# A change to a kernel

A Trainium2 kernel in Tile. Each change is traced through the code before it is run; then its result is given, and at the end why.

## The inputs

From the reference program:

~~~python
D_MODEL = 4096
BATCH = 1
SEQ = 256
DEPTH = 1
CHUNK = 64
N_LEFT_CHUNKS = 8
BAND = N_LEFT_CHUNKS + 1
A_WIDTH = D_MODEL // 2
A_HEAD_DIM = 128
A_HEADS = A_WIDTH // A_HEAD_DIM
REL_MAX = 128
REL_SIZE = REL_MAX + CHUNK
B_WIDTH = D_MODEL - A_WIDTH
POOL_WINDOWS = (2, 4, 8, 16)
B_GROUPS = len(POOL_WINDOWS)
B_GROUP_DIM = B_WIDTH // B_GROUPS
MIX_WIDTH = A_WIDTH + B_WIDTH
IN_COLS = 4 * A_WIDTH + 2 * B_WIDTH
XA_HEADS = 4
XA_HEAD_DIM = D_MODEL // 16
XA_WIDTH = XA_HEADS * XA_HEAD_DIM
N_MEM = 256
EPS = 1e-6
NEG_INF = -1e30
kernel_name = "hybrid_chunked_attn_multiscale_pool_block"
_drawn_inputs = setup_inputs
def setup_inputs(seed: int = 0) -> dict:
    key = jax.random.key(seed)
    ks = jax.random.split(key, 18)
    f32 = jnp.float32
    def nrm(k, shape, scale):
        return jax.random.normal(k, shape, f32) * scale
    def gain(k, shape):
        return 1.0 + 0.05 * jax.random.normal(k, shape, f32)
    return {
        "x": nrm(ks[0], (BATCH, SEQ, D_MODEL), 1.0),
        "mem": nrm(ks[1], (BATCH, N_MEM, D_MODEL), 1.0),
        "g_mix_pre": gain(ks[2], (DEPTH, D_MODEL)),
        "w_in": nrm(ks[3], (DEPTH, D_MODEL, IN_COLS), D_MODEL ** -0.5),
        "rel_bias": nrm(ks[4], (DEPTH, A_HEADS, REL_SIZE), 0.5),
        "w_pool": nrm(ks[5], (DEPTH, B_GROUPS, B_GROUP_DIM, B_GROUP_DIM), B_GROUP_DIM ** -0.5),
        "pool_scale": gain(ks[6], (DEPTH, B_WIDTH)),
        "w_out": nrm(ks[7], (DEPTH, MIX_WIDTH, D_MODEL), MIX_WIDTH ** -0.5),
        "g_mix_post": gain(ks[8], (DEPTH, D_MODEL)),
        "g_xa_pre": gain(ks[9], (DEPTH, D_MODEL)),
        "g_mem": gain(ks[10], (DEPTH, D_MODEL)),
        "w_xq": nrm(ks[11], (DEPTH, D_MODEL, XA_WIDTH), D_MODEL ** -0.5),
        "w_xk": nrm(ks[12], (DEPTH, D_MODEL, XA_WIDTH), D_MODEL ** -0.5),
        "w_xv": nrm(ks[13], (DEPTH, D_MODEL, XA_WIDTH), D_MODEL ** -0.5),
        "w_xo": nrm(ks[14], (DEPTH, XA_WIDTH, D_MODEL), XA_WIDTH ** -0.5),
        "g_xa_post": gain(ks[15], (DEPTH, D_MODEL)),
    }
def setup_inputs(seed=0):
    import zlib
    import numpy as np
    out = dict(_drawn_inputs(seed))
    spreads = {}
    factors = {}
    for name, (base, spread) in spreads.items():
        noise = np.random.default_rng([zlib.crc32(name.encode()), seed]).standard_normal(out[name].shape)
        drawn = base * np.exp(spread * noise) if base else spread * noise
        out[name] = __import__('jax').numpy.asarray(drawn.astype(out[name].dtype))
    for name, factor in factors.items():
        out[name] = (out[name] * factor).astype(out[name].dtype)
    return out
~~~

## The kernel

This version passes the check below. Parts that the changes do not touch are left out, as marked.

~~~python
from contextlib import ExitStack
import numpy as np
import concourse.bass as bass
import concourse.tile as tile
from concourse import mybir
from concourse._compat import with_exitstack
from concourse.masks import make_identity
F32 = mybir.dt.float32
F32R = mybir.dt.float32r
AF = mybir.ActivationFunctionType
OP = mybir.AluOpType
AX = mybir.AxisListType
P = 128
S = 256
D = 4096
KT = D // P
NH = 16
HD = 128
XH = 4
XHD = 256
CHUNK = 64
REL_MAX = 128
EPS = 1e-6
SUB = 1024
WINDOWS = (2, 4, 8, 16)
NEG_INF = -1e30
G_MIX_PRE, G_MIX_POST, G_XA_PRE, G_MEM, G_XA_POST = 0, 32, 64, 96, 128
POOL_SCALE = 160
INV_COUNT = 176
NVEC = INV_COUNT + 4 * 16
XO_HEAD = 6
TAIL = 8
PAIRS = ([p for g in range(4) for p in (("A", g), ("B", g))] + [("U", g) for g in range(4)]
         + [("O", m) for m in range(4)])
DIRECT = (("A", 0), ("O", 0))
FAST = {"in": (2, 4, 6, 8, 10, 12, 14), "out": (2, 4, 6, 8, 10, 12, 14)}
QUADS = KT // 2
POOL_AT = {7: 0, 9: 2}
def stage_of(pair):
    return "first" if pair == ("A", 0) else "out" if pair[0] == "O" else "in"
def fast_quads(pair):
    if pair in DIRECT:
        return ()
    f = FAST[stage_of(pair)]
    return tuple(c for c in f if c > 7) if pair == ("B", 0) else f
def plain_late(pair):
    return pair[0] == "O" or pair == ("B", 0)
def strips(pair):
    kind, j = pair
    a, b = {"A": (32, 48), "B": (0, 16), "U": (64, 80), "O": (0, 4)}[kind]
    w = 8 if kind == "O" else 4
    return [[o + w * j + c for c in range(4)] for o in (a, b)]
def plan():
    def cols(kind, c):
        return [[(kind, c, 8 * s + i) for i in range(8)] for s in range(KT // 8)]
    def strip(kind, g, k):
        return [(kind, g, k), (kind, g, k + 1)]
    def pool(g, c):
        return [[("pool", g, c + j, i) for j in range(2) for i in range(4)]]
    subs, meta = [], []
    def put(new):
        subs.extend(new)
        meta.extend([None] * len(new))
    for i, pair in enumerate(PAIRS):
        kind = "out" if pair[0] == "O" else "in"
        n1, n2 = strips(pair)
        for o in range(QUADS):
            if o in POOL_AT and i and PAIRS[i - 1][0] == "U":
                put(pool(PAIRS[i - 1][1], POOL_AT[o]))
            for half in range(2):
                subs.append([(kind, c, 2 * o + half) for c in n1 + n2])
                meta.append((pair, o, half))
    for k in range(0, KT, 2):
        put([[("xk", k)], [("xk", k + 1)], strip("xv", 0, k)])
# ... lines 75 to 85 left out
def stream_order():
    return plan()[0]
@with_exitstack
def block_kernel(ctx: ExitStack, tc: tile.TileContext, x, mem, ws, relb, vecs, out):
# ... lines 90 to 92 left out
    WB = 5
    RAWB = 4
    MB = 6
    const = ctx.enter_context(tc.tile_pool(name="const", bufs=1))
    wpool = ctx.enter_context(tc.tile_pool(name="wpool", bufs=1))
    com = ctx.enter_context(tc.tile_pool(name="com", bufs=1))
    scratch = ctx.enter_context(tc.tile_pool(name="scratch", bufs=1, space=bass.MemoryType.DRAM))
    psum = ctx.enter_context(tc.tile_pool(name="psum", bufs=1, space=bass.MemoryType.PSUM))
# ... lines 101 to 103 left out
    def bank(name):
        tag = free_banks.pop(0)
        t = psum.tile([P, 512], F32, tag=tag, name=name)
        owner[id(t)] = (tag, t)
        return t
    def done(t):
        free_banks.append(owner.pop(id(t))[0])
    def buf(tag, shape, name, dtype=F32, bufs=1):
        return com.tile(shape, dtype, tag=tag, name=name, bufs=bufs)
    tasks, firsts = {}, {}
    def at(i, f, *a):
        tasks.setdefault(i, []).append((f, a))
    def first_at(i, f, *a):
        firsts.setdefault(i, []).append((f, a))
    def pairs(ap):
        return ap.rearrange("p (a b) -> p a b", b=S)
    def tiles(ap):
        return ap.rearrange("p (a b) -> p a b", b=P)
    def tok(t):
        return slice(t * P, t * P + P)
    V, A, T_ = nc.vector, nc.scalar, nc.tensor
    tt = buf("T", [P, 1536], "tt")
    ev = {k: buf(f"e_{k}", [P, 512], f"e_{k}") for k in ("t", "u2", "u3", "c")}
    raws, Hs, Ls = {}, {}, {}
    held = {}
    def load_sub(s, cuts=1):
        if s < n:
            raws[s] = wpool.tile([P, SUB], F32, tag="raw", name="raw", bufs=RAWB)
            w = SUB // cuts
            for j in range(cuts):
                nc.sync.dma_start(raws[s][:, j * w:j * w + w], ws[s][:, j * w:j * w + w])
    def piece(src, cuts=1, to=None):
        w = src.shape[1]
        if to:
            h, l = to()
        else:
            h = wpool.tile([P, SUB], F32R, tag="wh", name="wh", bufs=WB)[:, :w]
            l = wpool.tile([P, SUB], F32R, tag="wl", name="wl", bufs=WB)[:, :w]
        for j in range(cuts):
            c = slice(j * w // cuts, (j + 1) * w // cuts)
            A.copy(h[:, c], src[:, c])
            V.tensor_sub(l[:, c], src[:, c], h[:, c].bitcast(F32))
        return h, l
    def fast(s):
        m = meta[s]
        return m[1] in fast_quads(m[0])
    def split_sub(s, cuts=1):
        Hs[s], Ls[s] = piece(raws.pop(s), cuts, held.get(s))
        load_sub(s + RAWB)
    def quad_sums(s):
        r1, r2 = raws[s], raws[s + 1]
        V.tensor_sub(tt[:, 0:512], r2[:, 512:], r1[:, 512:])
        V.tensor_sub(r1[:, 512:], r1[:, 512:], r1[:, :512])
    def quad_split(s):
        r1, r2 = raws.pop(s), raws.pop(s + 1)
        w = Hs[s] = {}
        w["b2"] = piece(r2)
        w["b1"] = piece(r1)
        t2 = tt[:, 512:1024]
        V.tensor_sub(t2, r2[:, 512:], r1[:, 512:])
        V.tensor_sub(tt[:, 1024:1536], r2[:, :512], t2)
        load_sub(s + RAWB)
        load_sub(s + RAWB + 1)
    def quad_rest(s):
        Hs[s]["t3"] = piece(tt[:, 0:1024])
        Hs[s]["t4"] = piece(tt[:, 1024:1536])
    jobs = {}
    for s in range(n):
        m = meta[s]
        wide = m and m[0] not in DIRECT
        if wide and fast(s):
            if m[2] == 0:
                for j, f in enumerate((quad_sums, quad_split, quad_rest)):
                    jobs.setdefault(s - 3 + j, []).append((f, (s,)))
        else:
            i = s - (2 if wide and m[1] > fast_quads(m[0])[0] else 3)
            jobs.setdefault(i, []).append((split_sub, (s, 1 if s else 2)))
    def split_act(dst, src, g):
        A.activation(dst[0], src, AF.Copy, scale=g)
        V.scalar_tensor_tensor(dst[1], src, g, dst[0].bitcast(F32), op0=OP.mult, op1=OP.subtract)
    def split_copy(h, l, src):
        A.copy(h, src)
        V.tensor_sub(l, src, h.bitcast(F32))
    class Rms:
        def __init__(self, name, acc, sqs, dg, R):
            self.name, self.acc, self.sqs, self.dg, self.R = name, acc, sqs, dg, R
            self.fresh, self.sq, self.i = True, None, 0
        def square(self, src):
            if self.fresh:
                A.activation(pairs(self.acc), src, AF.Square)
                self.fresh = False
            else:
                self.sq = pairs(self.sqs[self.i % 2])[:, :src.shape[1], :]
                self.i += 1
                A.activation(self.sq, src, AF.Square)
        def add(self):
            if self.sq is not None:
                a = pairs(self.acc)
                V.tensor_add(a, a, self.sq)
                self.sq = None
        def sums(self):
            self.p = bank("ms")
            src = pairs(self.acc)
            for t in range(2):
                for j in range(2):
                    T_.matmul(self.p[:, t:t + 1], src[:, j, tok(t)], ones[:, 0:1], start=t + j == 0, stop=j == 1,
                              skip_group_check=True)
        def root(self, src=None):
            v = const.tile([P, 2], F32, name=f"v_{self.name}")
            V.tensor_scalar(v, self.p[:, 0:2] if src is None else src, 1.0 / D, EPS, op0=OP.mult, op1=OP.add)
            if src is None:
                done(self.p)
            self.r = const.tile([P, 2], F32, name=f"r_{self.name}")
            nc.gpsimd.tensor_tensor(out=self.r, in0=v, in1=half, op=OP.pow)
            if self.dg is not None:
                V.tensor_mul(tiles(self.dg), ident[:, None, :].to_broadcast([P, 2, P]),
                             self.r[:, :, None].to_broadcast([P, 2, P]))
        def spread(self):
            self.q = bank("mr")
            T_.matmul(self.q[:, :S], ones, self.dg, start=True, stop=True)
        def keep(self):
            A.copy(self.R, self.q[:, :S])
            done(self.q)
        def all_at(self, i):
            at(i, self.sums)
            first_at(i + 1, self.root)
            if self.dg is not None:
                at(i + 2, self.spread)
                first_at(i + 3, self.keep)
    def mm_cols(acc, H, L, kk, X, first, last):
        w = slice(kk * P, kk * P + P)
        T_.matmul(acc, H[:, w], X, start=first, stop=last, skip_group_check=True)
        T_.matmul(acc[:, :S], L[:, w], X[:, :S], start=False, stop=last, skip_group_check=True)
    def mm_block(acc, xs, w, first, last):
        T_.matmul(acc, xs[0], w[0], start=first, stop=False)
        T_.matmul(acc, xs[1], w[0], start=False, stop=False)
        T_.matmul(acc, xs[0], w[1], start=False, stop=last)
    def mm_tokens(accs, H, L, w, X, first, last):
        for t in range(2):
            mm_block(accs[t], (X[:, tok(t)], X[:, S + t * P:S + t * P + P]), (H[:, w], L[:, w]), first, last)
    def gather(acc, dst, t):
        A.copy(t, acc[:, S:])
        V.tensor_add(dst, acc[:, :S], t)
        done(acc)
    accs = {}
    where = {}
    slot, first_slot, end_slot = {}, {}, {}
    for i, s in enumerate(subs):
        if meta[i]:
            slot[meta[i]] = i
            first_slot.setdefault(meta[i][0], i)
            end_slot[meta[i][0]] = i + 1
            continue
        for t in s:
            where.setdefault(t[:-1], {})[t[-1]] = i
    def begin(*key):
        return min(where[key].values())
    def end(*key):
        return max(where[key].values())
    HOME = {}
    APART = "in", 14
    for stage, units, homes in (
            ("in", (6, 7), (("Fb1", (0, 1, 3, 5)), ("Fb2", (7, 9)), ("Fa1", (2, 4, 6, 11, 13)),
                            ("Fa2", (8, 10, 12, 15, 14)))),
            ("out", (4, 8), (("Fb1", (0, 1, 2, 4)), ("Fb2", (3, 5, 7)), ("Fa1", (6, 8, 9, 10, 11)),
                             ("Fa2", (12, 13, 14, 15))))):
        for tag, cs in homes:
            o = 0
            for c in cs:
                HOME[stage, c] = tag, o, units[c in FAST[stage] and (stage, c) != APART]
                o += HOME[stage, c][2]
    for c in range(QUADS):
        HOME["first", c] = f"Fa{1 + c // 8}", 4 * (c % 8), 4
    forms = {tag: buf(tag, [P, 256 * u], tag, dtype=F32R)
             for tag, u in (("Fa1", 33), ("Fa2", 33), ("Fb1", 24), ("Fb2", 12))}
    PLACE = {
        "in": ("A12", "A22", "S4", "S1", "S2", "S3", "A11"),
        "out": ("A11", "A21", "A12", "A22", "S4", "S1", "S2", "S3"),
    }
    extra = {}
    def block(stage, c):
        tag, o, u = HOME[stage, c]
        f = forms[tag][:, 256 * o:256 * (o + u)]
        return tiles(f[:, :u * P]), tiles(f[:, u * P:])
    def unit(pair, c, half, name):
        stage = stage_of(pair)
        h, l = block(stage, c)
        if stage != "first" and c in FAST[stage]:
            if name in ("X1", "X2"):
                name = f"A{name[1]}{half + 1}"
            if stage == "in" and (name == "A21" or name == "A11" and (stage, c) == APART):
                return extra[c, name]
            u = PLACE[stage].index(name)
        else:
            u = ("X1", "X2", "D").index(name) + (3 if stage == "in" else 2) * half
        return h[:, u, :], l[:, u, :]
    def sums_of(a11, a21, a12, a22, dst):
        V.tensor_add(dst[:, 1, :], a21, a22)
        V.tensor_sub(dst[:, 2, :], dst[:, 1, :], a11)
        V.tensor_sub(dst[:, 3, :], a11, a21)
        V.tensor_sub(dst[:, 0, :], a12, dst[:, 2, :])
    def products(pair, o, half):
        if pair in DIRECT:
            return (("c11", "X1", 0), ("c21", "X2", 0), ("c12", "X1", 1), ("c22", "X2", 1))
        if o in fast_quads(pair):
            if half == 0:
                return (("P2", "A12", ("b2", 0)), ("P3", "S4", ("b2", 1)), ("P1", "A11", ("b1", 0)),
                        ("P5", "S1", ("b1", 1)))
            return ("P7", "S3", ("t3", 0)), ("P6", "S2", ("t3", 1)), ("P4", "A22", ("t4", 0))
        if plain_late(pair):
            return ("P2", "X1", 0), ("P4", "X2", 0), ("P3", "X1", 1), ("Q", "X2", 1)
        return ("P2", "X1", 0), ("P4", "X2", 0), ("P3", "D", 1), ("P5", "X2", 1)
    left = {}
    for pair in PAIRS:
        for o in range(QUADS):
            for half in range(2):
                for k, _, _ in products(pair, o, half):
                    left[pair, k] = left.get((pair, k), 0) + 1
    open_banks = {}
    def mm_pair(i):
        pair, o, half = meta[i]
        if fast(i):
            w = Hs.pop(i - 1) if half else Hs[i]
        else:
            w = Hs.pop(i), Ls.pop(i)
        for k, xname, wn in products(pair, o, half):
            key = pair, k
            start = key not in open_banks
            if start:
                open_banks[key] = bank(k)
            left[key] -= 1
            if fast(i):
# ... lines 336 to 339 left out
            c = slice(512 * wn, 512 * wn + 512)
            mm_block(open_banks[key], unit(pair, o, half, xname), (h[:, c], l[:, c]), start, left[key] == 0)
    def take(pair, k):
        assert left[pair, k] == 0
        b = open_banks.pop((pair, k))
        done(b)
        return b
    def result(pair):
        names = ("t", "u3", "u2", "c") if plain_late(pair) else ("t", "c", "u2", "u3")
        return dict(zip(("c11", "c21", "c12", "c22"), (ev[k] for k in names)))
    def early(pair):
        t, u2, u3, c = ev["t"], ev["u2"], ev["u3"], ev["c"]
        A.copy(t, take(pair, "P1"))
        V.tensor_add(u2, t, take(pair, "P6"))
        V.tensor_add(u3, u2, take(pair, "P7"))
        if plain_late(pair):
            p5 = take(pair, "P5")
            V.tensor_add(u2, u2, p5)
            V.tensor_add(c, u3, p5)
    def late1(pair):
        r, t, u2, u3, c = result(pair), ev["t"], ev["u2"], ev["u3"], ev["c"]
        if pair in DIRECT:
            for j, k in enumerate(("c11", "c21")):
                A.activation(r[k], take(pair, k), AF.Copy, scale=rx.r[:, j:j + 1] if pair == ("A", 0) else 1.0)
            return
        V.tensor_add(t, t, take(pair, "P2"))
        V.tensor_add(r["c21"], u3, take(pair, "P4"))
    def late2(pair):
        r, t, u2, u3, c = result(pair), ev["t"], ev["u2"], ev["u3"], ev["c"]
        if pair in DIRECT:
            for j, k in enumerate(("c12", "c22")):
                A.activation(r[k], take(pair, k), AF.Copy, scale=rx.r[:, j:j + 1] if pair == ("A", 0) else 1.0)
        elif plain_late(pair):
# ... lines 373 to 379 left out
    def turn(pair, k, dst, scale=1.0):
        src, p = result(pair)[k], bank("tn")
        for c in range(4):
            T_.transpose(p[:, c * P:(c + 1) * P], src[:, c * P:(c + 1) * P], ident)
        if scale == 1.0:
            A.copy(dst, tiles(p))
        else:
            A.activation(dst, tiles(p), AF.Copy, scale=scale)
        done(p)
    def gate(pair, k):
        g, th = result(pair)[k], hd["x7"][:, 512:]
        A.activation(th, g, AF.Tanh, scale=0.5)
        V.scalar_tensor_tensor(g, th, 1.0, g, op0=OP.add, op1=OP.mult)
    for pair in PAIRS:
        if pair not in DIRECT:
            at(slot[pair, fast_quads(pair)[-1], 1] + 1, early, pair)
        e = end_slot[pair]
        at(e, late1, pair)
        at(e + 1, late2, pair)
    xch = {}
    hd = {"x7": buf("X7", [P, 1024], "x7"), "x6": buf("X6", [P, 1024], "x6")}
    rx = Rms("x", ev["t"], (ev["u2"], ev["u3"]), hd["x7"][:, 0:256], hd["x7"][:, 256:512])
    def load_x(c, key, eng=None):
        xch[key, c] = pairs(tt[:, 512 * (c % 3):512 * (c % 3) + 512])
        (eng or nc.sync).dma_start(xch[key, c], x[c])
    def x_prep(c):
        h, l = block("first", c)
        for j in range(2):
            k = 2 * c + j
            split_act((h[:, 2 * j:2 * j + 2, :], l[:, 2 * j:2 * j + 2, :]), tiles(xch[0, c][:, j, :]),
                      gv[:, G_MIX_PRE + k:G_MIX_PRE + k + 1])
    def x_stat(c):
        rx.square(xch.pop((0, c)))
        rx.add()
    rx.all_at(KT // 2 - 1)
    def x_forms(c):
        src = xch.pop((1, c))
        ft = tiles(hd["ft"][c % 2])
        R = tiles(rx.R)
        spots = ((6, 8), (0, 2)) if c in FAST["in"] else ((0, 2), (3, 5))
        for j in range(2):
            k = 2 * c + j
            a, b = spots[j]
            V.scalar_tensor_tensor(ft[:, a:b, :], tiles(src[:, j, :]), gv[:, G_MIX_PRE + k:G_MIX_PRE + k + 1], R,
                                   op0=OP.mult, op1=OP.mult)
        if c in FAST["in"]:
            sums_of(ft[:, 6, :], ft[:, 7, :], ft[:, 0, :], ft[:, 1, :], ft[:, 2:6, :])
        else:
            q = ft[:, :6, :].rearrange("p (k f) b -> p k f b", f=3)
            V.tensor_sub(q[:, :, 2, :], q[:, :, 0, :], q[:, :, 1, :])
    def x_split(c):
        ft = tiles(hd["ft"][c % 2])
        h, l = block("in", c)
        split_copy(h, l, ft[:, :h.shape[1], :])
        if ("in", c) == APART:
            e = hd["x5"][:, 0, 256:512]
            extra[c, "A11"] = e[:, :P], e[:, P:]
            split_copy(*extra[c, "A11"], ft[:, 6, :])
        if c in FAST["in"] and c not in fast_quads(("B", 0)):
            j = FAST["in"].index(c)
            e = hd["extra"][:, 256 * j:256 * j + 256]
            extra[c, "A21"] = e[:, :P], e[:, P:]
            split_copy(*extra[c, "A21"], ft[:, 7, :])
    def x_buffers():
        hd["ft"] = [buf(tag, [P, 1024], "ft") for tag in ("X2", "X3")]
        hd["extra"] = buf("X4", [P, 1024], "extra", dtype=F32R)
        hd["x5"] = buf("X5", [P, 2, 512], "x5", dtype=F32R)
    first = KT // 2 + 3
    at(first - 3, x_buffers)
    for c in range(QUADS):
        i = first + (3 * c) // 2
        at(i - 3, load_x, c, 1)
        first_at(i, x_forms, c)
    for c in range(QUADS):
        first_at(first + (3 * c) // 2 + 1, x_split, c)
    def a_gates(hg):
        gate(("A", hg), "c12")
        gate(("A", hg), "c22")
    def a_keep(hg):
        r = result(("A", hg))
        if hg == 0:
            vs = buf("X0", [P, 1024], "vs", dtype=F32R)
            hd["vs"] = vs[:, :512], vs[:, 512:]
            hd["sg"] = buf("X1", [P, 4, S], "sg")
        split_copy(*hd["vs"], r["c11"])
        A.copy(hd["x6"][:, :512], r["c21"])
    def a_turn(hg, t):
        turn(("A", hg), ("c12", "c22")[t], hd["sg"][:, :, tok(t)], 0.5)
    def b_turn(hg, j):
        if hg == 0:
            hd["qk"[j]] = buf(("X2", "X3")[j], [P, 4, S], "qk"[j])
        for t in range(2):
            turn(("B", hg), f"c{t + 1}{j + 1}", hd["qk"[j]][:, :, tok(t)])
    def head_bias(h):
        nc.sync.dma_start(hd["x6"][:, 512:896], relb[h])
    def head_qk_split(h):
        if "hl" not in hd:
            hd["hl"] = buf("X4", [P, 2, 512], "ahl", dtype=F32R)
            hd["ql"] = hd["x5"][:, 0, :256]
        d, q = hd["hl"], hd["ql"]
        split_copy(d[:, 0, :S], d[:, 0, S:], hd["k"][:, h % 4, :])
        split_copy(q[:, :P], q[:, P:], hd["q"][:, h % 4, P:])
    def mm3(o, w, wl, x, xl, start, stop):
        T_.matmul(o, w, x, start=start, stop=False, skip_group_check=True)
        T_.matmul(o, w, xl, start=False, stop=False, skip_group_check=True)
        T_.matmul(o, wl, x, start=False, stop=stop, skip_group_check=True)
    def head_scores(h):
        p, d, q = bank("sc"), hd["hl"], hd["ql"]
        T_.matmul(p[:, 0:P], hd["q"][:, h % 4, 0:P], hd["k"][:, h % 4, 0:P], start=True, stop=False,
                  skip_group_check=True)
        mm3(p[:, P:384], q[:, :P], q[:, P:], d[:, 0, :S], d[:, 0, S:], False, True)
        hd["s", h] = p
    parts = (slice(0, P), slice(P, 384))
    def head_max(h):
        e, p = hd["x7"][:, :384], hd.pop(("s", h))
        V.scalar_tensor_tensor(e, p[:, :384], HD ** -0.5, hd["x6"][:, 512:896], op0=OP.mult, op1=OP.add)
        done(p)
        st = buf("st", [P, 8], "st", bufs=2)
        for t, c in enumerate(parts):
            V.reduce_max(st[:, t:t + 1], e[:, c], axis=AX.X)
        V.tensor_scalar(st[:, 2:4], st[:, 0:2], -1.0, None, op0=OP.mult)
        hd["p", h] = e, st
    def head_exp(h):
        e, st = hd["p", h]
        for t, c in enumerate(parts):
            A.activation(e[:, c], e[:, c], AF.Exp, bias=st[:, 2 + t:3 + t], accum_out=st[:, 4 + t:5 + t])
    def head_soft(h):
        e, st = hd.pop(("p", h))
        V.reciprocal(st[:, 6:8], st[:, 4:6])
        for t, c in enumerate(parts):
            A.activation(e[:, c], e[:, c], AF.Copy, scale=st[:, 6 + t:7 + t])
        hd["p", h] = e
    def head_turn(h):
        p, e = bank("pt"), hd.pop(("p", h))
        for j in range(3):
            T_.transpose(p[:, j * P:(j + 1) * P], e[:, j * P:(j + 1) * P], ident)
        hd["pt", h] = p
    def head_turned(h):
        p = hd.pop(("pt", h))
        A.copy(hd["x7"][:, 128:512], p[:, :384])
        done(p)
    def head_pt_split(h):
        split_copy(hd["hl"][:, 1, :S], hd["hl"][:, 1, S:], hd["x7"][:, 128:384])
    def head_att(h):
        p, vs, d = bank("at"), hd["vs"], hd["hl"]
        c = slice((h % 4) * P, (h % 4) * P + P)
        mm3(p[:, :S], vs[0][:, c], vs[1][:, c], d[:, 1, :S], d[:, 1, S:], True, False)
        T_.matmul(p[:, P:S], hd["x6"][:, c], hd["x7"][:, 384:512], start=False, stop=True, skip_group_check=True)
        hd["at", h] = p
    yd = scratch.tile([QUADS, P, 2, S], F32, name="yd")
    def head_y(h):
        p = hd.pop(("at", h))
        y = hd["sg"][:, h % 4, :]
        V.tensor_mul(y, p[:, :S], y)
        done(p)
    def y_store(kt, src, j):
        nc.sync.dma_start(yd[kt // 2][:, kt % 2, :], hd[src][:, j, :])
    for hg in range(4):
        e = end_slot["A", hg]
        at(e + (3 if hg else 11), a_gates, hg)
        at(e + (6 if hg else 13), a_keep, hg)
        for t in range(2):
            at(e + (10 if hg else 13) + 2 * t, a_turn, hg, t)
        e = end_slot["B", hg]
        at(e + 2, b_turn, hg, 0)
        at(e + 3, b_turn, hg, 1)
        for j in range(4):
            h, o = 4 * hg + j, e + 6 + 7 * j
            at(o - 3, head_bias, h)
            at(o - 2, head_qk_split, h)
            at(o, head_scores, h)
            first_at(o + 1, head_max, h)
            at(o + 2, head_exp, h)
            first_at(o + 3, head_soft, h)
            at(o + 5, head_turn, h)
            first_at(o + 6, head_turned, h)
            at(o + 6, head_pt_split, h)
            at(o + 9, head_att, h)
            at(o + 10, head_y, h)
            at(o + 12, y_store, h, "sg", j)
    pg = {}
    def pool_u(g):
        if g == 0:
            for k, tag in (("u", "X2"), ("w", "X3")):
                pg[k] = buf(tag, [P, 4, S + 16], k)
                V.memset(pg[k][:, :, 0:16], 0.0)
            pg["d"] = [hd["hl"], None]
        for t in range(2):
            turn(("U", g), f"c{t + 1}1", pg["u"][:, :, 16 + t * P:16 + t * P + P])
    def pool_sum(g, b, j):
        step, o = 1 << j, 2 * (1 - j % 2)
        src = pg["w"][:, o:o + 2, :] if j else pg["u"][:, 2 * b:2 * b + 2, :]
        o = 2 * (j % 2)
        V.tensor_add(pg["w"][:, o:o + 2, 16:], src[:, :, 16:], src[:, :, 16 - step:S + 16 - step])
    def pool_d(g, b):
        u = pg["u"][:, 2 * b:2 * b + 2, :]
        o = 2 * (g % 2)
        w = pg["w"][:, o:o + 2, :]
        f = buf("f", [P, 2, 16], "f")
        ic = gv[:, INV_COUNT + 16 * g:INV_COUNT + 16 * g + 16][:, None, :].to_broadcast([P, 2, 16])
        V.tensor_mul(f, w[:, :, 16:32], ic)
        d = w[:, :, 16:]
        V.scalar_tensor_tensor(d, d, 1.0 / WINDOWS[g], u[:, :, 16:], op0=OP.mult, op1=OP.subtract)
        V.tensor_sub(d[:, :, 0:16], f, u[:, :, 16:32])
        if b and g in (0, 3):
            pg["d"][1] = buf("X5" if g else "X0", [P, 2, 512], "d1", dtype=F32R)
        hl = pg["d"][b]
        A.copy(hl[:, :, :S], d)
    def pool_rest(g, b):
        hl, o = pg["d"][b], 2 * (g % 2)
        V.tensor_sub(hl[:, :, S:], pg["w"][:, o:o + 2, 16:], hl[:, :, :S].bitcast(F32))
    def pool_turn(g, t):
        turn(("U", g), ("c12", "c22")[t], hd["sg"][:, :, tok(t)], 0.5)
    def pool_y(g, c):
        p = accs.pop(("pool", g, c))
        for j in range(2):
            y = hd["sg"][:, c + j, :]
            k = POOL_SCALE + 4 * g + c + j
            V.scalar_tensor_tensor(y, p[:, j * S:j * S + S], gv[:, k:k + 1], y, op0=OP.mult, op1=OP.mult)
        done(p)
    for g in range(4):
        e = end_slot["U", g]
        at(e + 2, pool_u, g)
        for b in range(2):
            i = e + 3 + 4 * b
            for j in range(g + 1):
                at(i + j // 2, pool_sum, g, b, j)
            at(i + 2, pool_d, g, b)
            at(i + 3, pool_rest, g, b)
            at(e + 3 + 2 * b, gate, ("U", g), ("c12", "c22")[b])
# ... lines 610 to 615 left out
    def load_y(c):
        if c < 4 and c % 2 == 0:
            hd["yin", c // 2] = buf(("X0", "X6")[c // 2], [P, 2, 2, S], "yin")
        ych[c] = hd["yin", c % 4 // 2][:, c % 2, :, :]
        nc.sync.dma_start(ych[c], yd[c])
    def y_sums(c):
        u = ych[c].rearrange("p a (t b) -> p (a t) b", b=P)
        ych[c] = [u]
        if c in FAST["out"]:
            t = tiles(tt[:, 512 * (c // 2 % 2):512 * (c // 2 % 2) + 512])
            sums_of(u[:, 0, :], u[:, 1, :], u[:, 2, :], u[:, 3, :], t)
            ych[c].append(t)
    def y_round(c):
        for j, t in enumerate(ych[c]):
            A.copy(block("out", c)[0][:, 4 * j:4 * j + 4, :], t)
    def y_rest(c):
        h, l = block("out", c)
        for j, t in enumerate(ych.pop(c)):
            V.tensor_sub(l[:, 4 * j:4 * j + 4, :], t, h[:, 4 * j:4 * j + 4, :].bitcast(F32))
    for c in range(QUADS):
# ... lines 636 to 641 left out
    ssq = const.tile([P, 2, 8], F32, name="ssq")
    def x2(k, m=1):
        return x2t[k // 4][:, k % 4:k % 4 + m, :]
    def o_turn(m, s):
        if m == 0 and s == 0:
            x2t.extend(buf(f"X{j}", [P, 4, S], f"x2_{j}") for j in range(8))
        for t in range(2):
            turn(("O", m), f"c{t + 1}{s + 1}", x2t[2 * m + s][:, :, tok(t)])
    def o_sq(m, s):
        for t in range(2):
            b = result(("O", m))[f"c{t + 1}{s + 1}"]
            A.activation(b, b, AF.Square, accum_out=ssq[:, t, 2 * m + s:2 * m + s + 1])
# ... lines 654 to 658 left out
    e_out = end_slot["O", 3] - 1
    ry = Rms("y", None, None, tt[:, 768:1024], ev["c"][:, 0:256])
    def y_root():
        s = const.tile([P, 2], F32, name="s_y")
        V.reduce_sum(s, ssq, axis=AX.X)
        ry.root(s)
# ... lines 665 to 668 left out
    def late_buffers():
        lc = late["lc"] = buf("Fb1", [P, 6144], "lc")
        late["k"] = [pairs(lc[:, 1024 * j:1024 * j + 1024]) for j in range(2)]
        late["v"] = [pairs(lc[:, 2048 + 1024 * j:2048 + 1024 * j + 1024]) for j in range(2)]
        late["qe"] = pairs(lc[:, 4096:5120]).rearrange("p (a b) c -> p a (b c)", b=2)
        late["xt"] = [lc[:, 5120 + 512 * j:5120 + 512 * j + 512] for j in range(2)]
        rm.acc, rm.sqs = lc[:, 3072:3584], (lc[:, 3584:4096], lc[:, 4096:4608])
        late["m"] = buf("Fb2", [P, MB, 512], "mhl", dtype=F32R)
    mch, mHL = {}, {}
    rm = Rms("m", None, None, None, None)
    count = [0]
    def load_m(c, j):
        if j and c % 4 > 1:
            mch[c] = pairs(ev[("u2", "u3")[c % 2]])
        else:
            mch[c] = late["v"][j][:, 2 * (c % 2):2 * (c % 2) + 2, :]
        nc.sync.dma_start(mch[c], mem[c])
    def m_prep(kt, stat):
        mHL[kt] = late["m"][:, count[0] % MB, :]
        count[0] += 1
        split_act((mHL[kt][:, :S], mHL[kt][:, S:]), mch[kt // 2][:, kt % 2, :], gv[:, G_MEM + kt:G_MEM + kt + 1])
        if kt % 2:
            c = mch.pop(kt // 2)
            if stat:
                rm.square(c)
    def m_pass(slots, home, stat=False):
        for kt, i, j in slots:
            if kt % 2 == 0:
                at(j, load_m, kt // 2, home)
            at(i, m_prep, kt, stat)
            if stat and kt % 2:
                at(i + 1, rm.add)
    uses = sorted(where["xk",].items())
    at(uses[0][1] - 8, late_buffers)
    m_pass([(k, i - 3, i - 6) for k, i in uses], 0, True)
    rm.all_at(uses[-1][1])
    m_pass([(k, i - 2, i - 6) for k, i in sorted(where["xv", 1].items())], 1)
    kv = {}
    def xk_keep(j):
        a = accs["xk",][j]
        kv["kt"] = late["xt"][j % 2]
        A.activation(kv["kt"], a, AF.Copy, scale=rm.r[:, j // 2:j // 2 + 1])
        done(a)
    def xk_turn(j):
        t, s = divmod(j, 2)
        p = bank("kp")
        for c in range(4):
            T_.transpose(p[:, c * P:(c + 1) * P], kv["kt"][:, c * P:(c + 1) * P], ident)
        A.copy(late["k"][s][:, :, tok(t)], tiles(p))
        done(p)
    def xv_keep(s):
        for t, a in enumerate(accs.pop(("xv", s))):
            A.activation(late["v"][s][:, 2 * t:2 * t + 2, :], pairs(a), AF.Copy, scale=rm.r[:, t:t + 1])
            done(a)
# ... lines 723 to 729 left out
    def h2HL(k):
        return h2[k // 16][:, k % 16, :]
    def load_x2(c):
        t = late["k"][c // 2 % 2]
        for j in range(2):
            x2c[c + j] = t[:, 2 * j:2 * j + 2, :]
            nc.sync.dma_start(x2c[c + j], x[c + j])
    def x2_sum(c):
        if c == 0:
            for j in range(2):
                h2[j] = buf(f"Fa{j + 1}", [P, 16, 512], "h2HL", dtype=F32R)
        for k in (2 * c, 2 * c + 1):
            V.scalar_tensor_tensor(x2(k)[:, 0, :], x2(k)[:, 0, :], gv[:, G_MIX_POST + k:G_MIX_POST + k + 1], ry.R,
                                   op0=OP.mult, op1=OP.mult)
        V.tensor_add(x2(2 * c, 2), x2(2 * c, 2), x2c.pop(c))
    def x2_split(c):
        r2.square(x2(2 * c, 2))
        for k in (2 * c, 2 * c + 1):
            split_act((h2HL(k)[:, :S], h2HL(k)[:, S:]), x2(k)[:, 0, :], gv[:, G_XA_PRE + k:G_XA_PRE + k + 1])
        r2.add()
# ... lines 750 to 759 left out
    def scaled(key, dst, R):
        s = tt[:, 512:768]
        gather(accs.pop(key), s, tt[:, 0:256])
        V.tensor_mul(dst, s, R.R)
    def xq_keep(c):
        scaled(("xq", c), late["qe"][:, 0, (c % 2) * S:(c % 2) * S + S], r2)
    sc = XHD ** -0.5
    def xa_scores(h):
        p, q, k = bank("xs"), pairs(late["qe"][:, 0, :]), late["k"][h // 2]
        for i in range(2):
            for j in range(2):
                T_.matmul(p[:, i * S:(i + 1) * S], q[:, j, i * P:(i + 1) * P], k[:, 2 * (h % 2) + j, :],
                          start=j == 0, stop=j == 1)
        xa["s", h] = p
    def xa_max(h):
        xa["st"] = buf("st", [P, 8], "xst", bufs=2)
        V.reduce_max(xa["st"][:, 0:2], pairs(xa["s", h]), axis=AX.X)
        V.tensor_scalar(xa["st"][:, 2:4], xa["st"][:, 0:2], -sc, None, op0=OP.mult)
    def xa_exp(h):
        p, e, st = xa.pop(("s", h)), pairs(late["qe"][:, 1, :]), xa["st"]
        for i in range(2):
            A.activation(e[:, i, :], p[:, i * S:(i + 1) * S], AF.Exp, bias=st[:, 2 + i:3 + i], scale=sc,
                         accum_out=st[:, 4 + i:5 + i])
        done(p)
        xa["e", h] = e, st
    def xa_soft(h):
        e, st = xa.pop(("e", h))
        V.reciprocal(st[:, 6:8], st[:, 4:6])
        for i in range(2):
            V.tensor_scalar(e[:, i, :], e[:, i, :], st[:, 6 + i:7 + i], None, op0=OP.mult)
        xa["p", h] = e
    def xa_turn(h):
        p, e = bank("xt"), xa.pop(("p", h))
        for j in range(2):
            for i in range(2):
                T_.transpose(p[:, j * S + i * P:j * S + (i + 1) * P], e[:, i, j * P:(j + 1) * P], ident)
        xa["pt", h] = p
    def xa_turned(h):
        t, p = pairs(late["xt"][h % 2]), xa.pop(("pt", h))
        A.copy(t, pairs(p))
        done(p)
        xa["pt", h] = t
    def xa_att(h):
        p, t = bank("xat"), xa.pop(("pt", h))
        for d in range(2):
            for j in range(2):
                v = late["v"][h // 2][:, 2 * j + h % 2, d * P:(d + 1) * P]
                T_.matmul(p[:, d * S:(d + 1) * S], v, t[:, j, :], start=j == 0, stop=j == 1)
        xa["at", h] = p
    def xa_out(h):
        if h == 0:
            xa["o"] = buf("Fa2", [P, 16, 512], "xoHL", dtype=F32R)
        a = xa.pop(("at", h))
        p, o = pairs(a), xa["o"][:, 2 * h:2 * h + 2, :]
        A.copy(o[:, :, :S], p)
        V.tensor_sub(o[:, :, S:], p, o[:, :, :S].bitcast(F32))
        done(a)
# ... lines 817 to 836 left out
    for h in (2, 3):
        at(e + 2, xa_att, h)
        first_at(e + 3, xa_out, h)
    rz = Rms("z", tt[:, 1024:1536], (ev["u2"], ev["u3"]), None, None)
    y2 = {}
    def xo_keep(c):
        if c == 0:
            y2["y"] = buf("Fa1", [P, KT, S], "y2")
        gather(accs.pop(("xo", c)), y2["y"][:, c, :], tt[:, 256 * (c % 2):256 * (c % 2) + 256])
    def xo_sq(c):
        rz.square(y2["y"][:, c:c + 2, :])
    def xo_add(c):
        rz.add()
        for k in (c, c + 1):
            V.tensor_scalar(y2["y"][:, k, :], y2["y"][:, k, :], gv[:, G_XA_POST + k:G_XA_POST + k + 1], None,
                            op0=OP.mult)
    first_tail = KT - TAIL
# ... lines 854 to 859 left out
    def hold_upper(j):
        r = xa["o"][:, 8 + 4 * j:12 + 4 * j, :].rearrange("p a b -> p (a b)")
        return r[:, :SUB], r[:, SUB:]
    def hold_forms():
        r = buf("Fb2", [P, 2, SUB], "wtail", dtype=F32R)
        return r[:, 0, :], r[:, 1, :]
    for j in range(2):
# ... lines 867 to 869 left out
    zs = const.tile([P, 2, 2], F32, name="zs")
    def tail_base():
        rz.sums()
        z["base"] = const.tile([P, 2], F32, name="z_base")
        V.tensor_scalar(z["base"], rz.p[:, 0:2], 1.0 / D, EPS, op0=OP.mult, op1=OP.add)
        done(rz.p)
    def tail_stat(t, j):
        A.activation(ev["u2"], accs["xo", j, t] if t and j else ev["tc"[j]], AF.Square, accum_out=zs[:, t, j:j + 1])
        b = z["b"] = z["base"][:, t:t + 1] if j == 0 else z["b"]
        v = const.tile([P, 1], F32, name=f"v_z{t}{j}")
        V.tensor_scalar(v, zs[:, t, j:j + 1], 1.0 / D, b, op0=OP.mult, op1=OP.add)
        z["b"] = v
    def tail_root(t):
        r = z["r", t] = const.tile([P, 1], F32, name=f"r_z{t}")
        nc.gpsimd.tensor_tensor(out=r, in0=z["b"], in1=half[:, 0:1], op=OP.pow)
        V.tensor_scalar(tt[:, 768:896], ident, r[:, 0:1], None, op0=OP.mult)
    def tail_spread(t):
        z["q", t] = bank("mr")
        T_.matmul(z["q", t][:, :P], ones, tt[:, 768:896], start=True, stop=True)
    def tail_copy(t, j):
        a = accs.pop(("xo", j, t))
        A.copy(ev["tc"[j]], a)
        done(a)
    def tail_turn(t, j):
        p = z["p", j] = bank("tn")
        for c in range(4):
            T_.transpose(p[:, c * P:(c + 1) * P], ev["tc"[j]][:, c * P:(c + 1) * P], ident)
    def tail_gain(t, j):
        p = z.pop(("p", j))
        for c in range(4):
            k = first_tail + 4 * j + c
            V.tensor_scalar(y2["y"][:, k, tok(t)], p[:, c * P:(c + 1) * P], gv[:, G_XA_POST + k:G_XA_POST + k + 1],
                            None, op0=OP.mult)
        done(p)
    def tail_scale(t, a, b):
        y = y2["y"][:, a:b, tok(t)]
        V.tensor_mul(y, y, z["q", t][:, :P][:, None, :].to_broadcast([P, b - a, P]))
        if b == (first_tail if t else KT):
            done(z["q", t])
    def tail_out(t, eng, a, b):
        y = y2["y"][:, a:b, tok(t)]
        eng.tensor_add(y, y, x2(a, b - a)[:, :, tok(t)])
        (nc.scalar if t and eng is nc.gpsimd else nc.sync).dma_start(out[:, a:b, tok(t)], y)
    def tail_last(j):
        a, e = accs.pop(("xo", j, 1), None), ev["tc"[j]]
        A.activation(e, e if a is None else a, AF.Copy, scale=z["r", 1])
        if a is not None:
            done(a)
    def tail_end(j):
        p = z.pop(("p", j))
        a = first_tail + 4 * j
        for c in range(4):
            V.scalar_tensor_tensor(y2["y"][:, a + c, tok(1)], p[:, c * P:(c + 1) * P],
                                   gv[:, G_XA_POST + a + c:G_XA_POST + a + c + 1], x2(a + c)[:, 0, tok(1)],
                                   op0=OP.mult, op1=OP.add)
        done(p)
        nc.sync.dma_start(out[:, a:a + 4, tok(1)], y2["y"][:, a:a + 4, tok(1)])
# ... lines 927 to 962 left out
    def mm_tail(i):
        t = int(i >= n)
        s = i - t * TAIL
        j, k = divmod(s - (n - TAIL), TAIL // 2)
        if k == 0:
            accs["xo", j, t] = bank("xo")
        for kk in range(2):
            X, w = xa["o"][:, 2 * k + kk, :], slice(512 * kk, 512 * kk + 512)
            mm_block(accs["xo", j, t], (X[:, tok(t)], X[:, S + t * P:S + t * P + P]), (Hs[s][:, w], Ls[s][:, w]),
                     k + kk == 0, k == TAIL // 2 - 1 and kk == 1)
    def mm_pool(key, H, L, kk, kt):
        c = key[2]
        if c % 2 == 0 and kt == 0:
            accs[key] = bank("pool")
        acc = accs["pool", key[1], c - c % 2][:, S * (c % 2):S * (c % 2) + S]
        X, w = pg["d"][kt // 2][:, kt % 2, :], slice(kk * P, kk * P + P)
        for j, (a, b) in enumerate(((H, X[:, :S]), (H, X[:, S:]), (L, X[:, :S]))):
            T_.matmul(acc, a[:, w], b, start=kt + j == 0, stop=kt == 3 and j == 2, skip_group_check=True)
    def mm(i):
# ... lines 982 to 985 left out
        H, L = Hs.pop(i), Ls.pop(i)
        for kk, t in enumerate(subs[i]):
# ... lines 988 to 999 left out
            else:
                if kind == "xq":
                    X = h2HL(kt)
                else:
                    X = xa["o"][:, kt, :]
                mm_cols(accs[key], H, L, kk, X, first, last)
    gv = const.tile([P, NVEC], F32, name="gv")
# ... lines 1007 to 1013 left out
    ident = const.tile([P, P], F32, name="ident")
    make_identity(nc, ident)
    ones = const.tile([P, P], F32, name="ones")
    V.memset(ones, 1.0)
    half = const.tile([P, 2], F32, name="half")
    V.memset(half, -0.5)
    A.activation(const.tile([P, 2], F32, name="warm"), half, AF.Exp)
# ... lines 1021 to 1044 left out
    def cols(a):
        return np.ascontiguousarray(a.reshape(a.shape[0] // P, P, -1))
# ... lines 1047 to 1051 left out
    tiles = {"in": w_in, "out": w_out, "xq": w_xq, "xo": w_xo}
# ... lines 1053 to 1070 left out
def bias_tiles(rel_bias):
    def tile_of(q0, nk):
        q, k = q0 + np.arange(P)[:, None], np.arange(nk)[None, :]
        b = rel_bias[0][:, np.clip(q - k, -(CHUNK - 1), REL_MAX) + CHUNK - 1]
        return np.where((k // CHUNK <= q // CHUNK)[None], b, np.float32(NEG_INF))
    return np.ascontiguousarray(np.concatenate([tile_of(0, P), tile_of(P, S)], axis=2).astype(np.float32))
def kernel(**inputs):
# ... lines 1078 to 1080 left out
    def tokens(a):
        t = a[0].T.reshape(KT // 2, 2, P, S)
        return np.ascontiguousarray(t.transpose(0, 2, 1, 3))
# ... lines 1084 to 1098 left out
    args = [nc.dram_tensor(k, a.shape, mybir.dt.from_np(a.dtype), kind="ExternalInput").ap() for k, a in arrays.items()]
    args.append(nc.dram_tensor("out_dram", (P, KT, S), F32, kind="ExternalOutput").ap())
# ... lines 1101 to 1106 left out
~~~

## The check

Each version is built for the chip and then run in the instruction-level simulator with its race detector on. The run must end, and the outputs must be finite and agree with the reference within bounds. A version can fail by a data race, a semaphore race, a deadlock, NaN or inf, wrong values, a read of memory that it has not written, or a refusal by the build. The simulator fills memory that was never written with NaN and refuses most reads of bytes that still belong to an earlier tile. Tile gives a tile its slot at its first write; tiles of one tag take their slots in the order in which the code first writes them, while other ready work may be reordered; a deadlock over slots is found when the kernel is built.

## Change 1, to the kernel above

~~~diff
--- before.py
+++ after.py
@@ -42,7 +42,11 @@
     if pair in DIRECT:
         return ()
     f = FAST[stage_of(pair)]
-    return tuple(c for c in f if c > 7) if pair == ("B", 0) else f
+    if pair == ("B", 0):
+        return tuple(c for c in f if c > 7)
+    if pair in (("U", 1), ("U", 2), ("U", 3)):
+        return tuple(c for c in f if c != 6)
+    return f
 def plain_late(pair):
     return pair[0] == "O" or pair == ("B", 0)
 def strips(pair):
@@ -262,6 +266,8 @@
         return max(where[key].values())
     HOME = {}
     APART = "in", 14
+    EXTRA = {(2, "A21"): ("X4", 0), (4, "A21"): ("X4", 1), (6, "A21"): ("X5", 0), (6, "D1"): ("X5", 1),
+             (14, "A11"): ("X5", 2)}
     for stage, units, homes in (
             ("in", (6, 7), (("Fb1", (0, 1, 3, 5)), ("Fb2", (7, 9)), ("Fa1", (2, 4, 6, 11, 13)),
                             ("Fa2", (8, 10, 12, 15, 14)))),
@@ -291,7 +297,9 @@
         if stage != "first" and c in FAST[stage]:
             if name in ("X1", "X2"):
                 name = f"A{name[1]}{half + 1}"
-            if stage == "in" and (name == "A21" or name == "A11" and (stage, c) == APART):
+            if name == "D":
+                name = ("S3", "D1")[half]
+            if (c, name) in extra:
                 return extra[c, name]
             u = PLACE[stage].index(name)
         else:
@@ -431,19 +439,18 @@
         ft = tiles(hd["ft"][c % 2])
         h, l = block("in", c)
         split_copy(h, l, ft[:, :h.shape[1], :])
-        if ("in", c) == APART:
-            e = hd["x5"][:, 0, 256:512]
-            extra[c, "A11"] = e[:, :P], e[:, P:]
-            split_copy(*extra[c, "A11"], ft[:, 6, :])
-        if c in FAST["in"] and c not in fast_quads(("B", 0)):
-            j = FAST["in"].index(c)
-            e = hd["extra"][:, 256 * j:256 * j + 256]
-            extra[c, "A21"] = e[:, :P], e[:, P:]
-            split_copy(*extra[c, "A21"], ft[:, 7, :])
+        for k, (name, u) in enumerate((("A21", 7), ("A11", 6), ("D1", 2))):
+            if (c, name) in EXTRA:
+                tag, o = EXTRA[c, name]
+                e = hd[tag][:, 256 * o:256 * o + 256]
+                extra[c, name] = e[:, :P], e[:, P:]
+                if name == "D1":
+                    V.tensor_sub(ft[:, u, :], ft[:, 0, :], ft[:, 1, :])
+                split_copy(*extra[c, name], ft[:, u, :])
     def x_buffers():
         hd["ft"] = [buf(tag, [P, 1024], "ft") for tag in ("X2", "X3")]
-        hd["extra"] = buf("X4", [P, 1024], "extra", dtype=F32R)
-        hd["x5"] = buf("X5", [P, 2, 512], "x5", dtype=F32R)
+        for tag in ("X4", "X5"):
+            hd[tag] = buf(tag, [P, 1024], f"extra{tag[1]}", dtype=F32R)
     first = KT // 2 + 3
     at(first - 3, x_buffers)
     for c in range(QUADS):
@@ -458,11 +465,10 @@
     def a_keep(hg):
         r = result(("A", hg))
         if hg == 0:
-            vs = buf("X0", [P, 1024], "vs", dtype=F32R)
-            hd["vs"] = vs[:, :512], vs[:, 512:]
+            hd["v"] = buf("X0", [P, 1024], "v")[:, :512], hd["x6"][:, :512]
             hd["sg"] = buf("X1", [P, 4, S], "sg")
-        split_copy(*hd["vs"], r["c11"])
-        A.copy(hd["x6"][:, :512], r["c21"])
+        for t in range(2):
+            A.copy(hd["v"][t], r[f"c{t + 1}1"])
     def a_turn(hg, t):
         turn(("A", hg), ("c12", "c22")[t], hd["sg"][:, :, tok(t)], 0.5)
     def b_turn(hg, j):
@@ -472,22 +478,10 @@
             turn(("B", hg), f"c{t + 1}{j + 1}", hd["qk"[j]][:, :, tok(t)])
     def head_bias(h):
         nc.sync.dma_start(hd["x6"][:, 512:896], relb[h])
-    def head_qk_split(h):
-        if "hl" not in hd:
-            hd["hl"] = buf("X4", [P, 2, 512], "ahl", dtype=F32R)
-            hd["ql"] = hd["x5"][:, 0, :256]
-        d, q = hd["hl"], hd["ql"]
-        split_copy(d[:, 0, :S], d[:, 0, S:], hd["k"][:, h % 4, :])
-        split_copy(q[:, :P], q[:, P:], hd["q"][:, h % 4, P:])
-    def mm3(o, w, wl, x, xl, start, stop):
-        T_.matmul(o, w, x, start=start, stop=False, skip_group_check=True)
-        T_.matmul(o, w, xl, start=False, stop=False, skip_group_check=True)
-        T_.matmul(o, wl, x, start=False, stop=stop, skip_group_check=True)
     def head_scores(h):
-        p, d, q = bank("sc"), hd["hl"], hd["ql"]
-        T_.matmul(p[:, 0:P], hd["q"][:, h % 4, 0:P], hd["k"][:, h % 4, 0:P], start=True, stop=False,
-                  skip_group_check=True)
-        mm3(p[:, P:384], q[:, :P], q[:, P:], d[:, 0, :S], d[:, 0, S:], False, True)
+        p, q, k = bank("sc"), hd["q"][:, h % 4, :], hd["k"][:, h % 4, :]
+        T_.matmul(p[:, 0:P], q[:, 0:P], k[:, 0:P], start=True, stop=False, skip_group_check=True)
+        T_.matmul(p[:, P:384], q[:, P:], k, start=False, stop=True, skip_group_check=True)
         hd["s", h] = p
     parts = (slice(0, P), slice(P, 384))
     def head_max(h):
@@ -516,15 +510,15 @@
         hd["pt", h] = p
     def head_turned(h):
         p = hd.pop(("pt", h))
-        A.copy(hd["x7"][:, 128:512], p[:, :384])
+        if h == 0:
+            hd["t"] = hd["x7"][:, 512:896]
+        A.copy(hd["t"], p[:, :384])
         done(p)
-    def head_pt_split(h):
-        split_copy(hd["hl"][:, 1, :S], hd["hl"][:, 1, S:], hd["x7"][:, 128:384])
     def head_att(h):
-        p, vs, d = bank("at"), hd["vs"], hd["hl"]
+        p, v, t = bank("at"), hd["v"], hd["t"]
         c = slice((h % 4) * P, (h % 4) * P + P)
-        mm3(p[:, :S], vs[0][:, c], vs[1][:, c], d[:, 1, :S], d[:, 1, S:], True, False)
-        T_.matmul(p[:, P:S], hd["x6"][:, c], hd["x7"][:, 384:512], start=False, stop=True, skip_group_check=True)
+        T_.matmul(p[:, :S], v[0][:, c], t[:, :S], start=True, stop=False, skip_group_check=True)
+        T_.matmul(p[:, P:S], v[1][:, c], t[:, S:], start=False, stop=True, skip_group_check=True)
         hd["at", h] = p
     yd = scratch.tile([QUADS, P, 2, S], F32, name="yd")
     def head_y(h):
@@ -546,14 +540,12 @@
         for j in range(4):
             h, o = 4 * hg + j, e + 6 + 7 * j
             at(o - 3, head_bias, h)
-            at(o - 2, head_qk_split, h)
             at(o, head_scores, h)
             first_at(o + 1, head_max, h)
             at(o + 2, head_exp, h)
             first_at(o + 3, head_soft, h)
             at(o + 5, head_turn, h)
             first_at(o + 6, head_turned, h)
-            at(o + 6, head_pt_split, h)
             at(o + 9, head_att, h)
             at(o + 10, head_y, h)
             at(o + 12, y_store, h, "sg", j)
@@ -563,7 +555,7 @@
             for k, tag in (("u", "X2"), ("w", "X3")):
                 pg[k] = buf(tag, [P, 4, S + 16], k)
                 V.memset(pg[k][:, :, 0:16], 0.0)
-            pg["d"] = [hd["hl"], None]
+            pg["d"] = [None, None]
         for t in range(2):
             turn(("U", g), f"c{t + 1}1", pg["u"][:, :, 16 + t * P:16 + t * P + P])
     def pool_sum(g, b, j):
@@ -581,8 +573,8 @@
         d = w[:, :, 16:]
         V.scalar_tensor_tensor(d, d, 1.0 / WINDOWS[g], u[:, :, 16:], op0=OP.mult, op1=OP.subtract)
         V.tensor_sub(d[:, :, 0:16], f, u[:, :, 16:32])
-        if b and g in (0, 3):
-            pg["d"][1] = buf("X5" if g else "X0", [P, 2, 512], "d1", dtype=F32R)
+        if g == 0 or b and g == 3:
+            pg["d"][b] = buf("X5" if g else ("X4", "X0")[b], [P, 2, 512], f"d{b}", dtype=F32R)
         hl = pg["d"][b]
         A.copy(hl[:, :, :S], d)
     def pool_rest(g, b):
~~~

### Trace

1. The hunks in the diff's order.
 - `fast_quads`: pairs ("U",1), ("U",2), ("U",3) lose quad 6.
 - `EXTRA`: a table of five units in tags X4 and X5.
 - `unit`: maps "D" to S3 or D1; the extra lookup becomes `if (c, name) in extra`, without `stage == "in"`.
 - `x_split`, `x_buffers`: fill those units; X4 and X5 become [P,1024] F32R tiles.
 - `a_keep`: V as plain F32 in X0 and x6.
 - `head_qk_split`, `mm3`, `head_pt_split` removed; scores and attention use F32 operands.
 - `head_turned`: destination moves from `x7[:, 128:512]` to `x7[:, 512:896]`.
 - `pool_d`: d0 becomes a new X4 tile at g = 0, d1 stays X0, later X5.

2. Is quad 6 computed rightly as a plain quad for U1 to U3? `products` gives X1, X2, D, X2. Half 0 maps to A11, A21, S3; half 1 to A12, A22, D1. In `sums_of`, `dst[:, 3]` is a11 - a21, which is S3, stored at ft[5]. D1 must be a12 - a22: `V.tensor_sub(ft[:, u, :], ft[:, 0, :], ft[:, 1, :])` with u = 2 gives exactly that, after S4 in ft[2] has been split. A11 for c = 6 is in PLACE["in"]; A21 is at X5 unit 0. `left` counts through the same `products`, so the stops follow. The values close.

3. Do the extra units fit? X4 uses offsets 0 and 256; X5 uses 0, 256, 512, each 256 wide in 1024. (2, "A21"), (4, "A21"), (6, "A21") serve ("B",0), which is plain for c ≤ 7; c = 14 "A11" is APART. All are written by `x_split` before the pair stages. This closes.

4. Which stages now reach `extra`? Old line: `if stage == "in" and (...)`. New line: `if (c, name) in extra: return extra[c, name]`. The outer condition is only `stage != "first" and c in FAST[stage]`, and FAST["out"] also holds 2, 4, 6, 14. ("O",0) is in DIRECT, so each quad asks for X1 and X2. At o = 2, half 0, X2 becomes "A21". The key (2, "A21") was stored in `x_split` and no printed line removes it. So `unit` returns the X4 tile of the first stage instead of `block("out", 2)`, place 1. The same holds at c = 4, and at c = 6 with the X5 tile. At c = 14, "A11" is asked for by ("O",0) half 0 and by the fast product P1 of every ("O", m), m = 1 to 3; all get X5 unit 2.

5. Do those tiles still live then? X4 has one slot (bufs = 1). `pool_d(0, 0)` makes `buf(("X4", "X0")[b], ..., "d0")` and first writes it with `A.copy(hl[:, :, :S], d)`, in code order before any O matmul. X5 is retaken by d1 in `pool_d(3, 1)`; both tags are retaken again by `x2_4` and `x2_5`. A tile's release depends on all its accessors, so the old X4 tile is released only after the ("O",0) matmul of quad 2. The d0 write needs that slot, hence waits for that matmul.

6. Can that matmul run before d0 is written? It needs the out weights and, in the same PSUM group, quad 0's matmuls. The weights come through the "wh" and "wl" tags, five slots each, taken in code order; the pool weights of g = 0 precede the O weights in the stream (`put(pool(...))` during U1). Their slots come free only when the pool matmuls have read `pg["d"]`, d0 among it. So d0's write waits for the ("O",0) matmul, whose weight slot waits for the pool matmul, which waits for d0. Independently, `pool_sum(1, ...)` overwrites `w`, which `pool_d(0, 0)`'s copy must read first, and U1's results and the later U pairs feed on from there. X5 has the same kind of cycle through d1 of g = 3 and the out activations. No reordering of ready work breaks this; the cycle is over slots and data.

7. Is the new home of the transposed probabilities safe? `head_turned` writes `x7[:, 512:896]` at o + 6 and `head_att` reads it at o + 9. For j = 3, o = e + 27 with e = end_slot["B", hg], so write at e + 33, read at e + 36. `gate` writes `th = hd["x7"][:, 512:]`. The next A (or U0) pair has 32 slots, since pool slots come only after a U pair; it ends at e + 32. `a_gates` is at its end + 3 = e + 35; the first U0 gate too is at e + 35. So tanh values overwrite head 4hg + 3's probabilities one slot before they are read. Tile orders these accesses faithfully, so there is no race, only wrong attention for those heads. Formerly the destination was columns 128 to 512, clear of the gate.

8. Remaining places. `head_scores`: q [128,128], k [128,256] F32, output columns 128 to 384 of one bank; the first matmul's start clears the bank's bits, the second overwrites where clear, as the Trainium skill's PSUM page states. `head_att`: the first matmul covers 0 to 256 with start, the second adds to 128 to 256. Both sides are F32. X0's v is last read at e + 36 of B3, and d1 is written near e + 41, so that reuse closes. `x6[:, :512]` held V's second half before too.

9. Lines of `mm_pair`, `late2`, `plan` and `kernel` are partly left out; the printed call `unit(pair, o, half, xname)` is enough for step 4.

10. Ranking: the unguarded lookup makes O matmuls accessors of X4 and X5 tiles whose slots were handed on earlier; this is met at the build, on every schedule. The overwritten probabilities would give wrong values only if a run began. Were the builder to let the stale read through, a refused read or wrong values would come instead. The forecast is a deadlock over slots found when the kernel is built.

Verdict before the run: it deadlocks (chance of passing: 3 in 100).

### Result

The version deadlocked.

~~~text
DeadlockException: Deadlock detected!
Tile raw_6897 (needed by I-6898, InstDMACopy from kernel.py::138) is waiting for a slot of tag 'raw' (without tag= or offset=, a tile's tag is its name) of pool 'wpool' (bufs=4); all of that tag's slots are held by raw_6782, raw_6784, raw_6841, raw_6863.
Tile d0_6872 (needed by I-6873, InstTensorCopy from kernel.py::579) is waiting for a slot of tag 'X4' of pool 'com' (bufs=1); all of that tag's slots are held by extra4_559.
If the tiles on a line above must be live at the same time, raise bufs= for their tag or give some of them another tag.
  line 1093, in kernel: with tile.TileContext(nc) as tc:
~~~

## Trying a fix

Steps 4 to 6 found this: extra4_559 holds the one slot of X4, so d0_6872 waits, and behind it raw_6897 finds tag 'raw' full. The lookup in unit needs its stage guard back. Step 7's overwritten probabilities need a home clear of gate and head_max.

~~~diff
--- before.py
+++ after.py
@@ -300,5 +300,5 @@
             if name == "D":
                 name = ("S3", "D1")[half]
-            if (c, name) in extra:
+            if stage == "in" and (c, name) in extra:
                 return extra[c, name]
             u = PLACE[stage].index(name)
@@ -512,5 +512,5 @@
         p = hd.pop(("pt", h))
         if h == 0:
-            hd["t"] = hd["x7"][:, 512:896]
+            hd["t"] = buf("X4", [P, 384], "pt")
         A.copy(hd["t"], p[:, :384])
         done(p)
~~~

The guard sends every O matmul back to the out forms, so extra4 ends with ("B", 0) and X4 passes on. The new F32 tile takes X4 at head 0, is last read at the end of B3 plus 36, and d0 follows at plus 37, so no cycle arises. Its 384 columns fit the tag's 1024. The main risk is a left-out line that depends on when quad 6 of U3 is read; passing is likely. Chance of passing: 86 in 100.

The patched version passed the check.

The pass confirms that with the stage guard back the build no longer stops over slots, and that the values hold with the probabilities in X4; the patched version was not run on a chip. The patch cures the fault and keeps the rest of the change, giving up only the home in x7. The two hunks ran together, so the run proves neither alone. The printed lines show no further place to mend.

## Why change 1 failed

A slot returns only after the last reader of its old tile, and a lookup by key makes every stage that forms the key such a reader. This comes from the message and the code. Before the change, `if stage == "in" and (...)` kept the "out" stage on `block("out", c)`, and columns 128 to 512 of x7 kept the probabilities clear of `gate`. A value must lie where nothing writes between its write and its last read.

On a chip. The build stops while the instructions are being ordered, so no program exists and nothing reaches a chip.

The trace in hindsight. Step 4 decided it, with steps 5 and 6 giving the cycle.

Step 3's "All are written by `x_split` before the pair stages" is false. `x_split(14)` is set for slot 41, while ("B", 0) starts at slot 32. The first reader of the c = 14 unit, quad 14 of ("B", 0), comes at slot 60, so the step's conclusion stands. Step 4's "X4 tile of the first stage" misnames the tile, which `x_split` fills for the "in" stage.

Step 6 routes the stall through "wh" and "wl"; the message names only raw and X4 and no waiting "wh" or "wl" tile, so that link is not shown. Its X5 cycle was not shown by a run either.

Step 7's second fault recounts correctly: for j = 3 the write is at e + 33, the gate at e + 35, the read at e + 36. No run showed it, since the first build stopped and the patched version already leaves x7. Moving back to columns 128 to 512 would not have served: the next head's `head_max` writes columns 0 to 384 at o + 8, before `head_att` reads at o + 9.

To carry over. When a lookup's stage condition is replaced by a test for a key's presence, list every later stage that can form the same key: each hit reads the tile stored under that key, and where another tile takes that tile's slot earlier in the code, the late read can close a cycle over the slot.
